# A change to a kernel

A Trainium2 kernel in raw Bass. Each change is traced through the code before it is run; then its result is given, and at the end why.

## The inputs

From the reference program:

~~~python
D_MODEL = 2048
BATCH = 1
SEQ = 256
DEPTH = 1
N_MIXERS = 4
Q_BLOCK = 128
EPS = 1e-6
FOX_HEADS = 16
FOX_HEAD_DIM = D_MODEL // FOX_HEADS
LRU_WIDTH = 2688
LRU_BLOCKS = 16
LRU_BLOCK_DIM = LRU_WIDTH // LRU_BLOCKS
CONV_WIDTH = 4
LRU_C = 8.0
SB_HEADS = 16
SB_HEAD_DIM = D_MODEL // SB_HEADS
MLSTM_HEADS = 4
MLSTM_QK_DIM = D_MODEL // 2 // MLSTM_HEADS
MLSTM_V_DIM = D_MODEL // MLSTM_HEADS
MLSTM_CHUNK = 64
MLSTM_M_INIT = -1e30
D_FF = 4 * D_MODEL
N_ATT_HEADS = 8
HEAD_DIM = 128
ATT_WIDTH = N_ATT_HEADS * HEAD_DIM
MOBA_BLOCK = 256
MOBA_TOPK = 3
Q_CHUNK = 128
N_SGU_GROUPS = 8
SGU_GROUP_DIM = 128
SGU_WIDTH = N_SGU_GROUPS * SGU_GROUP_DIM
SGU_CHUNK = 128
IN_SPLITS = (ATT_WIDTH, ATT_WIDTH, ATT_WIDTH, ATT_WIDTH,
             SGU_WIDTH, SGU_WIDTH, SGU_WIDTH,
             D_MODEL, D_MODEL)
IN_WIDTH = 4 * ATT_WIDTH + 3 * SGU_WIDTH + 2 * D_MODEL
NEG_INF = -1e30
_drawn_inputs = setup_inputs
def setup_inputs(seed=0):
    out = dict(first_inputs(seed))
    for name, value in second_inputs(seed + 1).items():
        if name != "x":
            out[name + "_2"] = value
    return out
def setup_inputs(seed=0):
    import zlib
    import numpy as np
    out = dict(_drawn_inputs(seed))
    spreads = {}
    factors = {'norm_g_2': 8.0,
     'q_norm_g_2': 25.024,
     'k_norm_g_2': 26.042,
     'sgu_norm_g_2': 27.012,
     'b_spatial_2': 4.703}
    for name, (base, spread) in spreads.items():
        noise = np.random.default_rng([zlib.crc32(name.encode()), seed]).standard_normal(out[name].shape)
        drawn = base * np.exp(spread * noise) if base else spread * noise
        out[name] = __import__('jax').numpy.asarray(drawn.astype(out[name].dtype))
    for name, factor in factors.items():
        out[name] = (out[name] * factor).astype(out[name].dtype)
    return out
~~~

## The kernel

This version passes the check below. Parts that the changes do not touch are left out, as marked.

~~~python
import collections
from contextlib import ExitStack
import concourse.bass as bass
from concourse import mybir
ALU = mybir.AluOpType
ACT = mybir.ActivationFunctionType
AX = mybir.AxisListType
F32 = mybir.dt.float32
F32R = mybir.dt.float32r
P = 128
TOK = 256
NT = TOK // P
# ... lines 13 to 61 left out
def build(nc, stream, x, x_turned, fox_w_f, fox_b_f, norm_rows, norm_cols, w_spatial, b_spatial, head_cols, out):
    fox_scratch = nc.dram_tensor("cum_rows", (FOX_HEADS, TOK), F32, kind="Internal").ap()
    with ExitStack() as ctx:
# ... lines 65 to 294 left out
        vb_sums = sem("vb_sums")
# ... lines 296 to 820 left out
        def _(act):
# ... lines 822 to 1099 left out
            for j in range(4):
                next_split(c + 56 + j)
            boundary(2, FIRST["qkv"] - 8, lambda t: ff_square(3, t))
            c = FIRST["qkv"]
            def h_forms_hi(q):
                act.wait_ge(x_form_step, 4 * STEPS * FF_GROUPS + 6 * q + 6)
                nc.scalar.activation(qkv_forms.x_hi[:, q, :, :], qkv_forms.x_raw[q], ACT.Copy).then_inc(x_form_hi_ready, 1)
            for m in range(4):
                norm_block(2, 8 + m)
                next_split(c + 4 + m)
                res_square(2, 2 * m)
                res_square(2, 2 * m + 1)
            for m in range(4):
                next_split(c + 8 + m)
                if m >= 2:
                    h_forms_hi(m - 2)
            h_forms_hi(2)
            def vb_split(n, j):
                if n == 0:
                    next_split(c + 12 + j)
                else:
                    wide_split(c + 16, WIDE_GROUPS, j, qkv_forms, h_seven[0])
            def vb_in(n):
                act.wait_ge(rstd_ready, 3)
                for t in range(NT):
                    m = 2 * n + t
                    nc.scalar.activation(vb[:, t, n * GROUP_COLS:(n + 1) * GROUP_COLS], group_bank[n][t][:, :], ACT.Copy,
                                         scale=rstd[:, t:t + 1]).then_inc(vb_x, 1)
                    if m >= 2:
                        act.wait_ge(vb_sums, m - 1)
                    nc.scalar.activation(gelu_a[:, t, :], group_bank[n][t][:, :], ACT.Square,
                                         scale=rstd[:, t:t + 1]).then_inc(vb_sq1, 1)
                act.wait_ge(vb_sq1, 2 * n + 2)
                act.sem_inc(group_taken[n], 1)
            def vb_tanhs(n):
                for t in range(NT):
                    act.wait_ge(vb_cube, 2 * n + t + 1)
                    nc.scalar.activation(gelu_a[:, t, :], gelu_b[:, t, :], ACT.Tanh,
                                         scale=GELU_SCALE).then_inc(vb_tanh, 1)
            def vb_squares(n):
                for t in range(NT):
                    act.wait_ge(vb_gelu, 2 * n + t + 1)
                    nc.scalar.activation(gelu_a[:, t, :], vb[:, t, n * GROUP_COLS:(n + 1) * GROUP_COLS],
                                         ACT.Square).then_inc(vb_sq2, 1)
            vb_in(0)
            vb_split(0, 0)
            vb_tanhs(0)
            vb_split(0, 1)
            vb_squares(0)
            vb_split(0, 2)
            vb_split(0, 3)
            vb_in(1)
            for j in range(3):
                vb_split(1, j)
            vb_tanhs(1)
            vb_split(1, 3)
            vb_squares(1)
            def qkv_squares(i, block, half):
                t, n = divmod(block, 2)
                if half == 0:
                    act.wait_ge(join_step, 8 * (WIDE_GROUPS + i) + block + 5)
                    if 4 * i + block >= 2:
                        act.wait_ge(qkv_sq, 4 * i + block - 1)
                for head in range(2 * half, 2 * half + 2):
                    at = i * 8 + 4 * n + head
                    ins = nc.scalar.activation(gelu_a[:, n, head * P:(head + 1) * P],
                                               h_part[block][:, head * P:(head + 1) * P], ACT.Square,
                                               scale=rstd[:, t:t + 1], accum_out=head_sq[:, t, at:at + 1])
                if half == 1:
                    ins.then_inc(qkv_sq, 1)
            def qkv_scale(i, block):
                t, n = divmod(block, 2)
                act.wait_ge(join_step, 8 * (WIDE_GROUPS + i) + block + 5)
                start = i * 1024 + n * GROUP_COLS
                nc.scalar.activation(qkv[:, t, start:start + GROUP_COLS], h_part[block], ACT.Copy,
                                     scale=rstd[:, t:t + 1]).then_inc(qkv_in, 1)
            def qkv_part(i, at):
                block, piece = divmod(at, 3)
                if piece < 2:
                    qkv_squares(i, block, piece)
# ... lines 1180 to 1187 stand in the diff
                        for at in parts_after.get(j, ()):
                            qkv_part(i - 1, at)
            for block in range(4):
                qkv_scale(QKV_WIDE - 1, block)
            def uz_chunks(base, i, b):
                return (FIRST["sgu_uz"] + base * 16 + (i * 4 + 2 * b),
                        i + (FIRST["sgu_uz"] // RING + base * 4 + 1))
            act.wait_ge(forms_done, STEPS * (WIDE_GROUPS + QKV_WIDE))
            with act.Fori(0, 4) as i:
                for b in range(2):
                    g = i * 2 + b
                    c, lap = uz_chunks(0, i, b)
                    split(c, 2 * b, lap)
                    act.wait_ge(uz_scaled, g + 1)
                    nc.scalar.activation(uz_a[b], uz_x[b], ACT.Square).then_inc(uz_sq, 1)
                    split(c + 1, 2 * b + 1, lap)
                    act.wait_ge(uz_cube, g + 1)
                    nc.scalar.activation(uz_b[b], uz_a[b], ACT.Tanh, scale=GELU_SCALE).then_inc(uz_tanh, 1)
            with act.Fori(0, 4) as i:
                for b in range(2):
                    g = i * 2 + b
                    c, lap = uz_chunks(1, i, b)
                    split(c, 2 * b, lap)
                    act.wait_ge(uz_scaled, g + 9)
                    nc.scalar.activation(uz_a[b], uz_x[b], ACT.Tanh, scale=0.5).then_inc(uz_tanh, 1)
                    split(c + 1, 2 * b + 1, lap)
                    act.wait_ge(sgu_f, g + 1)
                    nc.scalar.activation(one(a_hi, g + 8), uz_a[b], ACT.Copy).then_inc(sgu_hi, 1)
            with act.Fori(0, 4) as i:
                for b in range(2):
                    g = i * 2 + b
                    c, lap = uz_chunks(2, i, b)
                    split(c, 2 * b, lap)
                    act.wait_ge(uz_scaled, g + 17)
                    nc.scalar.activation(uz_a[b], uz_x[b], ACT.Tanh, scale=0.5).then_inc(uz_tanh, 1)
                    split(c + 1, 2 * b + 1, lap)
            def moba_att_hi(n):
                act.wait_ge(att_f_ready, n - 15)
                nc.scalar.activation(one(a_hi, n - FOX_HEADS), att_f[:, :], ACT.Copy).then_inc(att_hi, 1)
            def gate_head(h, b, first):
                n = h + FOX_HEADS
                c = FIRST["gates"] + h * 8
                lap = h * 2 + (FIRST["gates"] // RING + 1)
                splits(c, lap, range(2))
                act.wait_ge(qk_turned, h + 1)
                nc.scalar.activation(q_head[:, :], turned[:, 0:TOK], ACT.Copy,
                                     scale=hscale[:, 0:1]).then_inc(q_ready, 1)
                if not first:
                    moba_att_hi(n - 1)
                splits(c, lap, range(2, RING))
                split(c + 4, 0, lap + 1)
                exps(n)
                for j in range(1, RING):
                    split(c + 4 + j, j, lap + 1)
                for t in range(NT):
                    nc.scalar.activation(gate[:, t, bass.ds(h * GROUP_COLS, GROUP_COLS)], gate_bank[b][t][:, :],
                                         ACT.Tanh, scale=half_rstd[:, t:t + 1]).then_inc(gate_ready, 1)
                act.wait_ge(gate_ready, h * 2 + 2)
                act.sem_inc(gate_taken[b], 1)
                keep_probT(n)
            act.wait_ge(scale_made, 2)
            act.wait_ge(half_rstd_ready, 1)
            gate_head(0, 0, True)
            gate_head(1, 1, False)
            with act.Fori(1, MOBA_HEADS // 2) as i:
                for b in range(2):
                    gate_head(i * 2 + b, b, False)
            def merged_to_hi(n):
                for b in range(2):
                    act.wait_ge(merged_turned, 2 * n + b + 1)
                    for q in range(2):
                        nc.scalar.activation(h_hi[:, 4 * n + 2 * b + q, :], bank[6 + b][:, q * TOK:(q + 1) * TOK],
                                             ACT.Copy, scale=0.5).then_inc(merged_hi, 1)
            c = FIRST["proj_b"]
            for k in range(16):
                next_split(c + k)
                if k == 1:
                    moba_att_hi(FOX_HEADS + MOBA_HEADS - 1)
            c = FIRST["proj_a"]
            for k in range(16):
# ... lines 1268 to 1276 left out
        def _(dve):
# ... lines 1278 to 1716 left out
            rest(c + 56, 0)
            for t in range(NT):
                ff_gain(2, t)
            rests(c + 56, range(1, RING))
            boundary(2, FIRST["qkv"] - 8, ff_drain, ff_total, lambda t: ff_gain(3, t))
            c = FIRST["qkv"]
            def h_forms(q):
                done = 4 * STEPS * FF_GROUPS + 6 * q
                if q:
                    dve.wait_ge(x_form_step, done)
                for b in range(2):
                    kt = 2 * SEVEN_PAIRS[q] + b
                    nc.vector.tensor_tensor(h_sum[b], h_hi[:, kt, :].bitcast(F32), h_lo[:, kt, :].bitcast(F32),
                                            ALU.add).then_inc(x_form_step, 1)
                a11, a21 = [h_sum[0][:, t * P:(t + 1) * P] for t in range(NT)]
                a12, a22 = [h_sum[1][:, t * P:(t + 1) * P] for t in range(NT)]
                s1, s2, s3, s4 = [qkv_forms.x_raw[q][:, f, :] for f in range(4)]
                dve.wait_ge(x_form_step, done + 2)
                nc.vector.tensor_tensor(s1, a21, a22, ALU.add).then_inc(x_form_step, 1)
                nc.vector.tensor_tensor(s3, a11, a21, ALU.subtract).then_inc(x_form_step, 1)
                dve.wait_ge(x_form_step, done + 3)
                nc.vector.tensor_tensor(s2, s1, a11, ALU.subtract).then_inc(x_form_step, 1)
                dve.wait_ge(x_form_step, done + 5)
                nc.vector.tensor_tensor(s4, a12, s2, ALU.subtract).then_inc(x_form_step, 1)
            def h_forms_lo(q):
                dve.wait_ge(x_form_hi_ready, STEPS * FF_GROUPS + q + 1)
                nc.vector.tensor_tensor(qkv_forms.x_lo[:, q, :, :], qkv_forms.x_raw[q],
                                        qkv_forms.x_hi[:, q, :, :].bitcast(F32),
                                        ALU.subtract).then_inc(x_form_ready, 1)
            dve.wait_ge(chunk_done, c)
            next_rest(c + 8)
            scale_of_rows(2)
            h_forms(0)
            next_rest(c + 9)
            h_forms(1)
            next_rest(c + 10)
            diagonal(3)
            h_forms(2)
            next_rest(c + 11)
            for q in range(STEPS):
                h_forms_lo(q)
            nc.vector.tensor_scalar(half_rstd[:, :], rstd[:, :], 0.5, None, ALU.mult).then_inc(half_rstd_ready, 1)
            def vb_cubes(n, t):
                m = 2 * n + t
                dve.wait_ge(vb_sq1, m + 1)
                nc.vector.tensor_scalar(gelu_b[:, t, :], gelu_a[:, t, :], GELU_CUBE, 1.0, ALU.mult,
                                        ALU.add).then_inc(vb_step, 1)
                dve.wait_ge(vb_step, m + 1)
                nc.vector.tensor_tensor(gelu_b[:, t, :], gelu_b[:, t, :], vb[:, t, n * GROUP_COLS:(n + 1) * GROUP_COLS],
                                        ALU.mult).then_inc(vb_cube, 1)
            def vb_gelus(n):
                cols_n = slice(n * GROUP_COLS, (n + 1) * GROUP_COLS)
                for t in range(NT):
                    dve.wait_ge(vb_tanh, 2 * n + t + 1)
                    nc.vector.scalar_tensor_tensor(out=vb[:, t, cols_n], in0=gelu_a[:, t, :], scalar=1.0,
                                                   in1=vb[:, t, cols_n], op0=ALU.add,
                                                   op1=ALU.mult).then_inc(vb_gelu, 1)
            def vb_totals(n):
                for t in range(NT):
                    dve.wait_ge(vb_sq2, 2 * n + t + 1)
                    nc.vector.tensor_reduce(vb_sq[:, t, 4 * n:4 * n + 4],
                                            gelu_a[:, t, :].rearrange("p (h d) -> p h d", h=4), AX.X,
                                            ALU.add).then_inc(vb_sums, 1)
            for t in range(NT):
                vb_cubes(0, t)
            next_rest(c + 12)
            vb_gelus(0)
            next_rest(c + 13)
            keep_rows(2)
            vb_totals(0)
            next_rest(c + 14)
            next_rest(c + 15)
            outer_sums(STEPS * WIDE_GROUPS, c + 20, 0, qkv_forms)
            inner_sum(STEPS * WIDE_GROUPS, 0, qkv_forms)
            last_sum(STEPS * WIDE_GROUPS, 0, qkv_forms)
            next_rest(c + 16)
            vb_cubes(1, 0)
            next_rest(c + 17)
            form_rest(STEPS * WIDE_GROUPS, qkv_forms)
            vb_cubes(1, 1)
# ... lines 1797 to 1807 stand in the diff
                    qkv_drain(QKV_WIDE - 1, t, n)
            dve.wait_ge(qkv_in, 4 * QKV_WIDE)
            dve.wait_ge(rows_ready, 2)
            def scale_tile(b, c, g):
                dve.wait_ge(chunk_done, c + 2)
                add_halves(uz_x[b], tile_sum[b]).then_inc(uz_summed, 1)
                dve.wait_ge(uz_summed, g + 1)
                dve.sem_inc(tile_taken[b], 1)
                nc.vector.tensor_tensor(uz_x[b], uz_x[b], rstd_rows[:, :], ALU.mult).then_inc(uz_scaled, 1)
                dve.wait_ge(uz_scaled, g + 1)
            with dve.Fori(0, 4) as i:
                for b in range(2):
                    g = i * 2 + b
                    c = FIRST["sgu_uz"] + (i * 4 + 2 * b)
                    rest(c, 2 * b)
                    scale_tile(b, c, g)
                    dve.wait_ge(uz_sq, g + 1)
                    nc.vector.tensor_scalar(uz_b[b], uz_a[b], GELU_CUBE, 1.0, ALU.mult, ALU.add).then_inc(uz_step, 1)
                    dve.wait_ge(uz_step, g + 1)
                    nc.vector.tensor_tensor(uz_a[b], uz_b[b], uz_x[b], ALU.mult).then_inc(uz_cube, 1)
                    rest(c + 1, 2 * b + 1)
                    dve.wait_ge(uz_tanh, g + 1)
                    nc.vector.scalar_tensor_tensor(out=one(u_gelu, g), in0=uz_b[b], scalar=1.0,
                                                   in1=uz_x[b], op0=ALU.add, op1=ALU.mult).then_inc(u_ready, 1)
            dve.wait_ge(scale_made, 2)
            dve.wait_ge(sgu_in, 32)
            with dve.Fori(0, 4) as i:
                for b in range(2):
                    g = i * 2 + b
                    c = FIRST["sgu_uz"] + 16 + (i * 4 + 2 * b)
                    dve.wait_ge(mix_done, g + 1)
                    for t in range(NT):
                        nc.vector.scalar_tensor_tensor(out=mixed[:, t * P:(t + 1) * P],
                                                       in0=mix_bank[b][:, t * P:(t + 1) * P], scalar=hscale[:, 2:3],
                                                       in1=one(b_s, g), op0=ALU.mult,
                                                       op1=ALU.add).then_inc(mixed_ready, 1)
                    rest(c, 2 * b)
                    scale_tile(b, c, g + 8)
                    dve.wait_ge(mixed_ready, g * 2 + 2)
                    nc.vector.scalar_tensor_tensor(out=mixed, in0=mixed, scalar=0.25, in1=one(u_gelu, g),
                                                   op0=ALU.mult, op1=ALU.mult).then_inc(mixed_u, 1)
                    dve.wait_ge(uz_tanh, g + 9)
                    nc.vector.scalar_tensor_tensor(out=uz_b[b], in0=uz_a[b], scalar=1.0, in1=uz_x[b],
                                                   op0=ALU.add, op1=ALU.mult).then_inc(zb_silu, 1)
                    dve.wait_ge(zb_silu, g + 1)
                    dve.wait_ge(mixed_u, g + 1)
                    nc.vector.tensor_tensor(uz_a[b], uz_b[b], mixed, ALU.mult).then_inc(sgu_f, 1)
                    rest(c + 1, 2 * b + 1)
                    dve.wait_ge(sgu_hi, g + 1)
                    nc.vector.tensor_tensor(one(a_lo, g + 8), uz_a[b], one(a_hi, g + 8).bitcast(F32),
                                            ALU.subtract).then_inc(sgu_ready, 1)
            with dve.Fori(0, 4) as i:
                for b in range(2):
                    g = i * 2 + b
                    c = FIRST["sgu_uz"] + 32 + (i * 4 + 2 * b)
                    rest(c, 2 * b)
                    scale_tile(b, c, g + 16)
                    dve.wait_ge(uz_tanh, g + 17)
                    nc.vector.scalar_tensor_tensor(out=one(za_silu, g), in0=uz_a[b], scalar=1.0,
                                                   in1=uz_x[b], op0=ALU.add, op1=ALU.mult).then_inc(za_ready, 1)
                    rest(c + 1, 2 * b + 1)
            def moba_gated(n):
                dve.wait_ge(pv_done, n + 1)
                nc.vector.scalar_tensor_tensor(out=att_f[:, :], in0=pv_sum[:, 0:TOK], scalar=0.5,
                                               in1=one(za_silu, n - FOX_HEADS), op0=ALU.mult,
                                               op1=ALU.mult).then_inc(att_f_ready, 1)
            def moba_att_lo(n):
                dve.wait_ge(att_hi, n + 1)
                dve.wait_ge(att_f_ready, n - 15)
                nc.vector.tensor_tensor(one(a_lo, n - FOX_HEADS), att_f[:, :],
                                        one(a_hi, n - FOX_HEADS).bitcast(F32),
                                        ALU.subtract).then_inc(att_ready, 1)
            def gate_head(h, first):
                n = h + FOX_HEADS
                c = FIRST["gates"] + h * 8
                rests(c, range(2))
                dve.wait_ge(q_ready, n + 1)
                nc.vector.tensor_scalar(k_head[:, :], turned[:, TOK:2 * TOK], hcols[:, 1:2], None,
                                        ALU.mult).then_inc(k_ready, 1)
                if not first:
# ... lines 1888 to 1962 left out
        def _(pool):
# ... lines 1964 to 2054 left out
            pool.wait_ge(vb_sums, 4)
# ... lines 2056 to 2161 left out
~~~

## The check

Each version is built for the chip and then run in the instruction-level simulator with its race detector on. The run must end, and the outputs must be finite and agree with the reference within bounds. A version can fail by a data race, a semaphore race, a deadlock, NaN or inf, wrong values, a read of memory that it has not written, or a refusal by the build. The simulator fills memory that was never written with NaN and refuses most reads of bytes that still belong to an earlier tile. The race detector takes semaphore waits and drains, with what follows from them, as order. Queue order serves between TensorE's matmuls and transposes, except in the row-tile case below; on another engine it does not order a compute instruction's write after an earlier compute instruction's read, whatever the distance. It also counts as data races, when nothing orders them, two engines on one PSUM bank and 32-partition quadrant, reads included; two matmuls from different row tiles of one tiling mode into one bank and quadrant; and two Pool instructions in which different Q7 cores both read or both write the same 16 partitions, the cores being counted from each operand's start partition. A wait on an engine's compute instruction covers its earlier compute instructions. Most reads of SBUF or PSUM bytes last written under another tensor's name are refused, padding included.

## Change 1, to the kernel above

~~~diff
--- before.py
+++ after.py
@@ -1180,8 +1180,9 @@
                 else:
                     qkv_scale(i, block)
             parts_after = {0: (0, 1), 2: (2, 3), 3: (4, 5), 6: (6, 7), 7: (8, 9), 10: (10, 11)}
-            act.wait_ge(vb_sums, 4)
             for i in range(QKV_WIDE):
+                if i == 1:
+                    act.wait_ge(vb_sums, 4)
                 for j in range(0 if i else RING, WIDE_CHUNKS):
                     wide_split(c + 16 + 16 * i, WIDE_GROUPS + i, j, qkv_forms, h_seven[i % 2])
                     if i:
@@ -1797,11 +1798,12 @@
             next_rest(c + 18)
             vb_gelus(1)
             next_rest(c + 19)
-            vb_totals(1)
             for i in range(QKV_WIDE):
                 for q in range(0 if i else 1, STEPS):
                     wide_step(c + 16 + 16 * i, WIDE_GROUPS + i, q, qkv_forms,
                               (lambda t, n: qkv_drain(i - 1, t, n)) if i and q == 0 else None)
+                    if i == 0 and q == 1:
+                        vb_totals(1)
                 wide_join(c + 16 + 16 * i, WIDE_GROUPS + i, h_seven[i % 2], h_part)
             for t in range(NT):
                 for n in range(2):
~~~

### Trace

1. The diff, hunk by hunk.
   - Hunk 1 (ACT) moves `act.wait_ge(vb_sums, 4)` from before the `for i in range(QKV_WIDE)` loop to the head of trip `i == 1`. It touches `vb_sums`, and through it `gelu_a` and `vb_sq`.
   - Hunk 2 (DVE) removes `vb_totals(1)` from after `next_rest(c + 19)`.
   - Hunk 2 also inserts it after `wide_step(..., q=1, ...)` in trip `i == 0`. It touches `gelu_a` (read), `vb_sq[:, t, 4:8]` (write), `vb_sq2` (wait) and `vb_sums` (increment).

2. Does `vb_totals(1)` still run exactly once? At `i == 0` the loop is `range(0 if i else 1, STEPS)`, so q starts at 1. ACT calls `h_forms_hi` for q = 0, 1, 2, and DVE runs `for q in range(STEPS): h_forms_lo(q)`, each waiting for a further hi form. This fits STEPS = 3, giving q = 1, 2 at i = 0. The condition holds once, at the first trip, and `vb_sums` still gets 2 from n=0 and 2 from n=1, total 4.

3. What did the ACT wait protect? `qkv_squares` writes `gelu_a[:, n, head * P:(head + 1) * P]`, and `vb_totals(1)` reads `gelu_a[:, t, :]` on DVE. The first `qkv_part` is guarded by `if i:`, so it belongs to trip i=1, j=0, as `qkv_part(0, 0)`. The moved wait stands before that j loop. Both DVE reductions have therefore finished before any square of block 0 is written. Later trips inherit this from ACT's earlier wait.

4. Does trip i=0 on ACT touch `gelu_a`? Its printed body is only `wide_split(c + 16, WIDE_GROUPS, j, qkv_forms, h_seven[0])` for j from RING. The body of `wide_split` is left out. Its arguments are the chunk, forms and `h_seven`, not `gelu_a`. The same function runs as `vb_split(1, 0..3)` before the old wait, between the `gelu_a` writes of `vb_in(1)` and `vb_squares(1)`, so the printed order already places it outside that wait.

5. Did i=0 splits rely on the old wait transitively, for DVE work such as `vb_gelus(1)` or `next_rest(c + 19)`? Trips i=1 and i=2 call the same `wide_split` with no new `vb_sums` value to wait on, so its reuse of ring slots must be guarded by waits inside it. Those waits are not printed. No printed dependency of a split runs through `vb_sums`.

6. The read after write in the moved reduction: `vb_totals(1)` waits for `vb_sq2 >= 3`, then 4. `vb_squares(1)` is what increments it, and ACT issues those squares before the i loop. Between them and the reduction nothing on ACT overwrites `gelu_a`, by steps 3 and 4. The data are still the squares of `vb`, so the totals are unchanged.

7. Could the new places form a cycle? DVE now runs `wide_step(q=1)` before supplying `vb_sums` 3 and 4. That step needs ACT splits from j=4 on. Had the ACT wait stayed in front of i=0, ACT would hold those splits until 4 while DVE held 4 until the splits. Hunk 1 removes exactly that edge. ACT proceeds through i=0 freely, DVE finishes q=1, meets `vb_sq2` 4 already issued, reaches `vb_sums` 4, then goes on to q=2. ACT at i=1 waits for an event that needs no ACT work of i=1.

8. Other waiters on `vb_sums`: `vb_in(1)` waits for `m - 1`, that is 1 and 2, met by `vb_totals(0)`, which is unmoved. Pool has `pool.wait_ge(vb_sums, 4)`; it is merely met later. Whether Pool feeds `wide_step(q=1)` after that wait lies in left-out lines. The printed DVE and ACT code shows no wait on a Pool result there.

9. `vb_sq` on DVE: the moved write goes to columns 4 to 7, disjoint from n=0's columns 0 to 3. Its known gate to Pool is the increment on the reduction itself, which signals at completion. `qkv_squares` puts its sums into `head_sq`, another tensor. Operands and shapes are unchanged, so no build rule is newly met, and `vb_sums` keeps one incrementing engine in order.

10. Weighing: the riskiest access is ACT's first square into `gelu_a` at i=1 against DVE's later reduction; the wait under `if i == 1:` closes it. The two hunks match, since the relaxed ACT wait is what lets the delayed reduction be reached. The residue is Pool's unseen order. The forecast is a pass.

Verdict before the run: it passes the check (chance of passing: 88 in 100).

### Result

The version passed the check.

## Why change 1 passed

A near version deadlocked:

~~~text
DeadlockException: Deadlock detected!
simulate(): machine quiescent with 49 timeline(s) still parked — deadlock:
  core 0 I-12354: parked on SemWait { wait: SyncWait { sync_type: semaphore, id: 104, ant_name: Some("hi_ready"), wait_mode: sem_ge_imm, wait_value: Some(409), wait_reg: None }, receive_overhead_ns: 7 }
  core 0 I-13374: parked on SemWait { wait: SyncWait { sync_type: semaphore, id: 222, ant_name: Some("vb_sums"), wait_mode: sem_ge_imm, wait_value: Some(4), wait_reg: None }, receive_overhead_ns: 35 }
[cut]
~~~

From that version to this one:

~~~diff
--- before.py
+++ after.py
@@ -1181,6 +1181,7 @@
                     qkv_scale(i, block)
             parts_after = {0: (0, 1), 2: (2, 3), 3: (4, 5), 6: (6, 7), 7: (8, 9), 10: (10, 11)}
-            act.wait_ge(vb_sums, 4)
             for i in range(QKV_WIDE):
+                if i == 1:
+                    act.wait_ge(vb_sums, 4)
                 for j in range(0 if i else RING, WIDE_CHUNKS):
                     wide_split(c + 16 + 16 * i, WIDE_GROUPS + i, j, qkv_forms, h_seven[i % 2])
~~~

The place most likely to break was a circular wait between ACT and DVE. DVE now runs `vb_totals(1)`, which supplies `vb_sums` 3 and 4, only after `wide_step` with q = 1 in trip `i == 0`. That step needs ACT's splits of trip 0. The near version kept `act.wait_ge(vb_sums, 4)` in front of the loop, so ACT held those splits until the totals while DVE held the totals until the splits. Its message fits: one instruction is parked on `vb_sums` at 4 and another on `hi_ready` at 409. The message names no engines. Pool also prints a wait for `vb_sums` 4 and may be the first, and the second is likely a consumer of ACT's missing splits.

In this version `if i == 1:` puts the wait after all trip-0 splits, so ACT feeds DVE's q = 1 step first and the totals follow.

The wait still does its data work. The first writes that `qkv_squares` makes to `gelu_a` lie under `if i:`, so they come after it, and DVE's reductions of `gelu_a` have completed by then. The deciding rule comes from the code: a wait must not stand before work that its own increment depends on.

On a chip. No chip run of this version is shown, and a pass in the simulator leaves that open.

The trace in hindsight. Step 7 decided it: it named the cycle of the near version, down to splits withheld by the `vb_sums` wait, and the line that breaks it. Step 3 closed the other risk, the overwrite of `gelu_a`. The counts hold: two reductions per `vb_totals` give 4, and `vb_in(1)` waits for 1 and 2.

Steps 4 and 5 rested on the left-out body of `wide_split`, step 7 on that of `wide_step`, and step 8 on Pool's left-out lines. STEPS = 3 was inferred from the `h_forms_hi` calls. The pass settles for the simulator that Pool's later wake-up closes no cycle and that the trip-0 splits needed nothing from the old wait.

To carry over. When a producer's increment is moved later behind work fed by another engine, check that the other engine's wait for that increment moves past the work it must supply, yet stays before its first overwrite of the buffer being read.
